# Gated delta-rule layer, then sliding-window sink attention, each with layer norm

A Trainium2 kernel in raw Bass, and a series of changes to it. Each change is traced through the code, then its result is given.

Each engine has its own instruction stream, and explicit semaphores order every exchange between them. `PLANS` gives one sorted event list per pipeline stage, which PE, ACT and DVE walk in the same order: PE projects 64 groups into PSUM banks 0 and 1 as three products of high and low parts, while heads pass through token transposes (T), decay matrices (M), block inverse levels (L) and a chunk scan (A, B, C). ACT makes the high parts, evacuates groups and runs the table functions; DVE makes the low parts and the elementwise products; SP issues most of the loads and stores. An output stage with layer norm follows, then 32 attention units in which logits, softmax, value products and output gates are interleaved, and a second output stage.

## The inputs

The reference program's inputs, by name, type and shape:

~~~text
x: float32 [1, 1024, 1024]
a_w_in: float32 [1, 1024, 4112]
a_conv: float32 [1, 4, 3072]
a_a_log: float32 [1, 8]
a_dt_bias: float32 [1, 8]
a_norm_g: float32 [1, 128]
a_w_out: float32 [1, 1024, 1024]
b_w_in: float32 [1, 1024, 2304]
b_sinks: float32 [1, 16]
b_w_out: float32 [1, 1024, 1024]
c_w_in: float32 [0, 1024, 4112]
c_f_bias: float32 [0, 16]
c_q_norm: float32 [0, 64]
c_k_norm: float32 [0, 64]
c_w_out: float32 [0, 1024, 1024]
d_w_in: float32 [0, 1024, 4112]
d_conv: float32 [0, 4, 1024]
d_gate_bias: float32 [0, 16]
d_norm_g: float32 [0, 128]
d_w_out: float32 [0, 1024, 1024]
ln_g: float32 [2, 1024]
ln_b: float32 [2, 1024]
~~~

## The kernel

This version passes the check below. Parts that the changes do not touch are left out, as marked.

~~~python
from contextlib import ExitStack
import numpy as np
import concourse.bass as bass
from concourse import mybir
F32 = mybir.dt.float32
F32R = mybir.dt.float32r
ALU = mybir.AluOpType
ACT = mybir.ActivationFunctionType
P = 128
SEQ = 1024
DM = 1024
NT = SEQ // P
NK = DM // P
HALF = 512
ALPHA = float(4 ** 0.25)
EPS = 1e-6
LN_EPS = 1e-5
NEG = -1e30
GH = 8
CONV_K = 4
QKV_TILES = 3 * GH
TILES = QKV_TILES + GH
GDN_IN = 4112
GATE_COL = 128 * TILES
QKV_GROUPS = 2 * QKV_TILES
SH = 16
HD = 64
KVH = 2
SWA_Z0 = 1280
SCALE = HD ** -0.5
UNITS = SH // 4 * NT
WR = 9
SLICES = 2 * NK
TOKEN_BANKS = (0, 1, 6, 7)
PASSES = 3
GROUP = NK * PASSES
STEP = 3
AT_ROOTS, AT_SCALE, AT_OUT = 0.175, 0.185, 0.2
AT_TOKEN = (0.215, 0.25)
AT_MATRIX, AT_MATRIX_STEP = 0.29, 0.02
AT_BLOCKS, AT_INVERSE, AT_INVERSE_STEP = 0.4, 0.465, 0.02
AT_SCAN, AT_SCAN_STEP = 0.54, 0.026
LAST_BLOCKS, LAST_INVERSE, LAST_SCAN, LAST_SCAN_STEP = 0.21, 0.23, 0.32, 0.028
OUT_BANKS = (0, 2, 4, 0, 2, 0, 2, 0)
EARLY = (3, 6)
def slices_before(n, refill):
    if n < 4:
        return (2 * n, 2 * n + 1)
    if n == 4:
        return range(NK, WR)
    return range(WR, SLICES) if n == refill else ()
def plan(p):
    if p < GH:
        groups = list(range(6 * p, 6 * p + 6))
    elif p < GH + 2:
        groups = list(range(QKV_GROUPS + GH * (p - GH), QKV_GROUPS + GH * (p - GH + 1)))
    else:
        groups = []
    last = 2 * TILES - 2
    events = []
    for i, g in enumerate(groups):
        t0 = GROUP * i
        for q in range(0, GROUP, STEP):
            events.append((t0 + q, 0, ("mm", g, q)))
        end = t0 + GROUP - 0.5
        events.append((end, 1, ("end", g, 0)))
        if g % 2 == 0 and g // 2 + 1 < TILES:
            events.append((t0 + 4, 1, ("weights", g // 2 + 1, 0)))
            if g // 2 + 2 < TILES:
                events.append((t0 + 16, 1, ("fetch", g // 2 + 2, 0)))
        if g % 2 == 0 and g // 2 + 1 < TILES:
            events.append((t0 + 9, 1, ("low", g // 2 + 1, 0)))
        for k in range(5 if g < QKV_GROUPS else 2):
            if g < last:
                events.append((end + 0.2 + k * 4.2, 2, ("piece", g, k)))
            elif k == 0:
                events.append((end + 0.2, 2, ("piece", g, k)))
    span = GROUP * max(len(groups), 1)
    slots = []
    if 0 <= p - 3 < GH or 0 <= p - 2 < GH:
        slots += [(AT_ROOTS, ("OF", 0))]
    if 0 <= p - 3 < GH:
        slots += [(AT_SCALE, ("OS", 0)), (AT_OUT, ("OT", 0))]
    if p == GH + 2:
        slots += [(0.1 + 0.2 * k, ("W", k)) for k in range(EARLY[0])]
    if 0 <= p - 2 < GH:
        slots += [(AT_SCALE, ("VS", 0))]
    if 0 <= p - 1 < GH:
        slots += [(AT_TOKEN[i], ("T", i)) for i in range(2)]
        slots += [(AT_MATRIX + AT_MATRIX_STEP * c, ("M", c)) for c in range(NT + 1)]
    for r in (p - 3, p - 2):
        if 0 <= r < GH:
            blocks, inverse, scan, step = (AT_BLOCKS, AT_INVERSE, AT_SCAN, AT_SCAN_STEP) if r < GH - 1 else \
                                          (LAST_BLOCKS, LAST_INVERSE, LAST_SCAN, LAST_SCAN_STEP)
            items = [(blocks, ("X", 0))] + [(inverse + AT_INVERSE_STEP * i, ("L", i)) for i in range(4)]
            items += [(scan + step * (3 * c + i), ("ABC"[i], c)) for c in range(NT) for i in range(3)]
            shift = p - 2 - r
            slots += [(at - shift, (n, c, r)) for at, (n, c) in items if 0 <= at - shift < 1]
    for at, item in slots:
        events.append((at * span, 3, (item + (0,))[:3]))
    events.sort(key=lambda e: (e[0], e[1]))
    out = [e[2] for e in events]
    if p == GH + 2:
        out += [("piece", last, 1), ("piece", last + 1, 1)]
    return out
PLANS = [plan(p) for p in range(GH + 3)]
class Link:
    def __init__(self, eng, sem):
        self.eng, self.sem, self.n = eng, sem, 0
    def next(self, ins):
        ins.then_inc(self.sem, 1)
        self.n += 1
    def wait(self):
        self.eng.wait_ge(self.sem, self.n)
def hybrid_trunk(nc, x, a_w_in, a_conv, a_a_log, a_dt_bias, a_norm_g, a_w_out, b_w_in, b_sinks, b_w_out,
                 ln_g, ln_b, rope_cos, rope_sin, out, stop=None):
    wa = a_w_in[0]
    wb = b_w_in[0]
    w_out = [a_w_out[0], b_w_out[0]]
    blocks_in = nc.dram_tensor("blocks_in", [2, NT * 4, 32, 32], F32).ap()
    blocks_out = nc.dram_tensor("blocks_out", [2, NT * 4, 32, 32], F32).ap()
    ctx = ExitStack()
    with ctx:
        def sem(name):
            return ctx.enter_context(nc.semaphore(name))
        taken = [0]
        def sbuf(stack, name, shape, dt=F32):
            taken[0] += -(-4 * int(np.prod(shape[1:])) // 32) * 32
            return stack.enter_context(nc.sbuf_tensor(name, shape, dt))
        ps = ctx.enter_context(nc.psum_tensor("ps", [P, 8, HALF], F32))
# ... lines 131 to 137 left out
        def head_buffers(odd, spare):
            for i in (1,) if odd else (0, 2):
                qT[i] = sbuf(st, f"qT{i}", [P, SEQ])
                kT[i] = sbuf(st, f"kT{i}", [P, SEQ])
            nT[odd] = sbuf(st, f"nT{odd}", [P, NT, P])
            if not spare:
                late_buffers(odd)
        def late_buffers(odd):
            k_dec[odd] = sbuf(st, f"k_dec{odd}", [P, NT, P])
            v_tok[odd] = sbuf(st, f"v_tok{odd}", [P, NT, P])
            aT[odd] = sbuf(st, f"aT{odd}", [P, NT, P])
# ... lines 149 to 301 left out
        L = []
# ... lines 303 to 344 left out
        def bank_free(eng, g):
            if g < 0:
                eng.wait_ge(s_gev, g + 3)
            elif g < QKV_GROUPS:
                eng.wait_ge(s_evac, g + 1)
            else:
                eng.wait_ge(s_zt, g - QKV_GROUPS + 1)
        def channel_tile(w):
            return (w % 3) * GH + w // 3 if w < QKV_TILES else w
        @block.sync
        def _(sp):
# ... lines 356 to 362 left out
            for h in range(GH):
                sp.wait_ge(s_m, NT * (h + 1))
                for b in range(4):
                    sp.dma_start(blocks_in[h % 2].rearrange("(c b) j i -> b j c i", b=4)[b],
# ... lines 367 to 379 left out
            def out_stage(i):
                s = L[i]
                for k in range(NK):
                    if i == 0 and k < 2:
                        sp.wait_ge(s_tr, 2 * GH)
                        sp.wait_ge(s_av, NT * (GH - 1))
                    if k >= 2:
                        sp.wait_ge(s["wolo"], k - 1)
                    sp.dma_start(wo_raw[:, k % 2, :], w_out[i][k * P:(k + 1) * P, :]).then_inc(s["wr"][k % 2], 16)
                sp.wait_ge(s["olo"], NK)
                sp.dma_start(lng[:, :], ln_g[i].partition_broadcast(P)).then_inc(s["params"], 16)
                sp.dma_start(lnb[:, :], ln_b[i].partition_broadcast(P)).then_inc(s["params"], 16)
                for t in range(NT):
                    if i == 0:
                        if t >= 2:
                            sp.wait_ge(s["yev"], 2 * (t - 1))
                        sp.dma_start(xres[:, t % 2, :], x[0, t * P:(t + 1) * P, :]).then_inc(s["x"][t % 2], 16)
                        if t == 3 or t == NT - 1:
                            b = t // 4
                            if b:
                                sp.wait_ge(q_kvlo, 1)
                            else:
                                sp.wait_ge(s_gated, 2 * GH)
                            sp.dma_start(kv_raw[:, :, :], wb_tiles[:, 4 * b:4 * b + 4, DM:DM + 2 * P])\
                              .then_inc(q_kvraw, 16)
                    else:
                        sp.wait_ge(s["ln"], t + 1)
                        sp.dma_start(out[0, t * P:(t + 1) * P, :], yr[:, t % 2, :]).then_inc(s["o"][t % 2], 16)
            out_stage(0)
            if stop == 0:
                sp.wait_ge(L[0]["ln"], NT)
                sp.dma_start(out[0].rearrange("(t p) n -> p t n", p=P), tok[:, :, :]).then_inc(s_out, 16)
                sp.wait_ge(s_out, 16)
                return
            sp.wait_ge(L[0]["y"], NT)
            sp.dma_start(cosr[:, :, :], rope_cos.rearrange("(t p) d -> p t d", p=P)).then_inc(q_small, 16)
# ... lines 416 to 478 left out
        def _(pe):
# ... lines 480 to 491 left out
            for w in range(QKV_TILES):
                buf = (qT[0], kT[0], qT[1])[w // 8]
                mm = pe.transpose(ps[:, 2, CONV_K * w:CONV_K * (w + 1)], buf[0:CONV_K, (w % 8) * P:(w % 8 + 1) * P],
                                  ident[0:CONV_K, 0:CONV_K])
            mm.then_inc(s_ctr, 1)
            pe.wait_ge(s_xlo, 2 * NT)
            def project(g, q):
                w, b = g // 2, g % 2
                if q == 0:
                    pe.wait_ge(s_whi, w + 2)
                    pe.wait_ge(s_wlo, w + 2)
                    if g >= 0:
                        bank_free(pe, g - 2)
                for i in range(q, q + STEP):
                    k, j = i // PASSES, i % PASSES
                    lhs = (w_hi, w_hi, w_lo)[j][w % 2]
                    rhs = (act_hi, act_lo, act_hi)[j]
                    mm = pe.matmul(ps[:, g % 2, :], lhs[:, k, :], rhs[:, k, HALF * b:HALF * (b + 1)],
                                   start=(i == 0), stop=(i == GROUP - 1))
                if q + STEP == GROUP:
                    mm.then_inc(s_group, 1)
            for g in (-2, -1):
                for q in range(0, GROUP, STEP):
                    project(g, q)
            pe.wait_ge(s_gev, 2)
            for c in range(NT):
                mm = pe.transpose(ps[:, 3, 16 * c:16 * (c + 1)], gates[:, c * P:(c + 1) * P], ident[0:16, 0:16])
            mm.then_inc(s_gtr, 1)
            pe.wait_ge(s_gd, 3)
            g_all = sc["g"][:, :, :].rearrange("p h c -> p (h c)")
            pe.matmul(ps[:, 3, 128:192], tri[:, :], g_all, start=True, stop=True)
            pe.matmul(ps[:, 3, 192:256], tri[:, P - 1:P].broadcast_to([P, P]), g_all,
                      start=True, stop=True).then_inc(s_gc, 1)
            def token_major(h, i):
                if i == 0:
                    pe.wait_ge(s_silu, 6 * (h + 1))
                    if h >= 1:
                        pe.wait_ge(s_m, NT * h)
                    if h >= 2:
                        pe.wait_ge(s_xl, 2 * (h - 1))
                        pe.wait_ge(s_otev, 2 * (h - 1))
                if 2 * h + i > 0:
                    pe.wait_ge(s_tev, 2 * h + i)
                    pe.wait_ge(s_sk, 4 * (2 * h + i))
                for bank, src in ((6, qT[h % 3]), (7, kT[h % 3]), (5, vT)):
                    for c in range(4):
                        mm = pe.transpose(ps[:, bank, c * P:(c + 1) * P],
                                          src[:, (4 * i + c) * P:(4 * i + c + 1) * P], ident[:, :])
                mm.then_inc(s_tr, 1)
            def scores(h, c):
                if c == 0:
                    pe.wait_ge(s_tev, 2 * h + 2)
                    pe.wait_ge(s_sk, NT * (h + 1))
                else:
                    pe.wait_ge(s_dp, NT * h + c)
                pe.matmul(ps[:, 7, 0:P], sc["g"][:, h, c:c + 1].broadcast_to([P, P]), tri[:, :],
                          start=True, stop=True).then_inc(s_gcr, 1)
                if c >= 2:
                    pe.wait_ge(s_m, NT * h + c - 1)
                bank = 5 + c % 2
                cut = slice(c * P, (c + 1) * P)
                pe.matmul(ps[:, bank, 0:P], kT[h % 3][:, cut], kT[h % 3][:, cut], start=True, stop=True)
                pe.matmul(ps[:, bank, P:2 * P], kT[h % 3][:, cut], qT[h % 3][:, cut],
                          start=True, stop=True).then_inc(s_kk, 1)
            def level(h, i):
                n = nT[h % 2]
                if i == 0:
                    pe.wait_ge(s_xr, h + 1)
                    pe.wait_ge(s_m, NT * min(h + 2, GH))
                    if h >= 1:
                        pe.wait_ge(s_otev, 2 * h)
                elif i == 1:
                    pe.wait_ge(s_ut, 2 * h + 1)
                elif i == 2:
                    pe.wait_ge(s_xl, 2 * h + 1)
                else:
                    pe.wait_ge(s_ut, 2 * h + 2)
# ... lines 569 to 588 left out
            def with_state(h, c):
                if c == 0:
                    return
                cut = slice(c * P, (c + 1) * P)
                pe.wait_ge(s_state, 7 * h + c)
                pe.wait_ge(s_o, NT * h + c)
                pe.matmul(ps[:, 2, 0:P], kT[h % 3][:, cut], state[:, :], start=True, stop=True).then_inc(s_ks, 1)
                if 7 * h + c - 1 > 0:
                    pe.wait_ge(s_oq, 7 * h + c - 1)
                pe.matmul(ps[:, 3, 0:P], qT[h % 3][:, cut], state[:, :], start=True, stop=True).then_inc(s_qs, 1)
            def solve(h, c):
                if c == 0:
                    pe.wait_ge(s_xl, 2 * h + 2)
                    pe.wait_ge(s_vs, h + 1)
                    rhs = v_tok[h % 2][:, 0, :]
                else:
                    pe.wait_ge(s_resid, 7 * h + c)
                    rhs = resid[:, :]
                if 7 * h + c > 0:
                    pe.wait_ge(s_oq, 7 * h + c)
                pe.matmul(ps[:, 3, P:2 * P], xT[:, c, :], rhs, start=True, stop=True).then_inc(s_y, 1)
            def update(h, c):
                pe.wait_ge(s_vnew, NT * h + c + 1)
                if c == 0 and h >= 1:
                    pe.wait_ge(s_o, NT * h)
                if c < NT - 1:
                    pe.matmul(ps[:, 4, 0:P], k_dec[h % 2][:, c, :], v_new[:, :], start=True, stop=True)\
                      .then_inc(s_su, 1)
                pe.matmul(ps[:, 2, P:2 * P], aT[h % 2][:, c, :], v_new[:, :], start=True, stop=True)\
                  .then_inc(s_av, 1)
            def transpose_out(h):
                pe.wait_ge(s_oscaled, h + 1)
                pe.wait_ge(s_m, NT * min(h + 2, GH))
                for b in range(2):
                    for c in range(4):
                        mm = pe.transpose(ps[:, 5 + b, c * P:(c + 1) * P], o_tok[:, 4 * b + c, :], ident[:, :])
                    mm.then_inc(s_ot, 1)
            for p, events in enumerate(PLANS):
                for kind, a, b in events:
                    if kind == "mm":
                        project(a, b)
                    elif kind == "T":
                        token_major(p - 1, a)
                    elif kind == "OT":
                        transpose_out(p - 3)
                    elif kind == "M" and a < NT:
                        scores(p - 1, a)
                    elif kind == "L":
                        level(b, a)
                    elif kind == "A":
                        with_state(b, a)
                    elif kind == "B":
                        solve(b, a)
                    elif kind == "C":
                        update(b, a)
            def project_step(n, k):
                bl, t = n // NT, n % NT
                w = (2 * P, HALF, HALF)[bl]
                sl = ((bl - 1) * NK + k) % WR
                hi, lo = (kv_hi[:, k, :], kv_lo[:, k, :]) if bl == 0 else (ws_hi[:, sl, :], ws_lo[:, sl, :])
                if k == 0:
# ... lines 650 to 654 left out
                    if n >= 4:
                        pe.wait_ge(q_rope, n - 3)
                if bl >= 1 and t == 0:
                    pe.wait_ge(q_lo, (bl - 1) * NK + k + 1)
                for j in range(PASSES):
# ... lines 660 to 664 left out
            def project_tokens(n):
                for k in range(NK):
                    mm = project_step(n, k)
                mm.then_inc(q_group, 1)
            def out_stage(i):
                s = L[i]
                def turn(t):
                    pe.wait_ge(s["ln"], t + 1)
                    for b in range(2):
                        n = 2 * t + b
                        if n >= 4:
                            pe.wait_ge(s["xlo"], n - 3)
                        elif n >= 2:
                            pe.wait_ge(s["yev"], 6)
                        for k in range(4):
                            mm = pe.transpose(ps[:, 4 + (n + 2) % 4, k * P:(k + 1) * P],
                                              tok[:, t, (4 * b + k) * P:(4 * b + k + 1) * P], ident[:, :])
                        mm.then_inc(s["xtr"], 1)
                before = (None, None, None, 0, 1, 3, 4, 5)
                def step(t, k):
                    for half in range(2):
                        for j in range(PASSES):
                            lhs = (act_hi, act_hi, act_lo)[j]
                            rhs = (wo_hi, wo_lo, wo_hi)[j][k]
                            mm = pe.matmul(ps[:, OUT_BANKS[t] + half, :], lhs[:, k, t * P:(t + 1) * P],
                                           rhs[:, HALF * half:HALF * (half + 1)],
                                           start=(k == 0 and j == 0), stop=(k == NK - 1 and j == PASSES - 1))
                    if k == NK - 1:
                        mm.then_inc(s["y"], 1)
# ... lines 694 to 714 left out
            def turn_tokens(n):
                pe.wait_ge(q_rope, n + 1)
                if n >= 2:
                    pe.wait_ge(q_tev, n - 1)
                for c in range(2 if n < NT else 4):
                    mm = pe.transpose(ps[:, 2 + n % 2, c * P:(c + 1) * P], qr[:, n % 2, c * P:(c + 1) * P], ident[:, :])
                mm.then_inc(q_tr, 1)
# ... lines 722 to 738 left out
            def logits(u):
                jj, n = u // NT, u % NT
                if u >= 1:
                    pe.wait_ge(s_logit, u)
                for i in range(4):
                    r = 64 * (i % 2)
                    mm = pe.matmul(ps[:, 2 + i % 2, 256 * (i // 2):256 * (i // 2 + 1)],
                                   bT[r:r + 64, 2 * jj + i // 2, n * P:(n + 1) * P],
                                   kd[r:r + 64, jj // 2, n * P:(n + 2) * P], start=True, stop=True)
                mm.then_inc(s_s, 1)
# ... lines 749 to 763 left out
            def turn_probs(u):
                pe.wait_ge(s_norm, u + 1)
                for w, done in ((0, s_pe0), (1, s_pe1)):
                    if u >= 1:
                        pe.wait_ge(done, u)
                    for i in range(4):
                        mm = pe.transpose(ps[:, 4 + w, i * P:(i + 1) * P], logit[:, u % 2, i, w * P:(w + 1) * P],
                                          ident[:, :])
                    mm.then_inc(s_pt, 1)
# ... lines 773 to 795 left out
        def _(act):
            own = Link(act, s_act)
            def fetch(w):
                if w >= 0:
                    act.wait_ge(s_wlo, w + 1)
                if w < 0:
                    act.dma_start(w_raw[:, :, 0:16], wa_tiles[:, :, GATE_COL:GDN_IN]).then_inc(s_wraw, 16)
                else:
                    c0 = P * channel_tile(w)
                    act.dma_start(w_raw[:, :, :], wa_tiles[:, :, c0:c0 + P]).then_inc(s_wraw, 16)
            def high(w):
                act.wait_ge(s_wraw, 16 * (w + 2))
                if w >= 1:
                    act.wait_ge(s_group, 2 * w)
                act.activation(w_hi[w % 2][:, :, :], w_raw[:, :, :], ACT.Copy).then_inc(s_whi, 1)
# ... lines 811 to 836 left out
            def evacuate(g):
                b = g % 2
                act.wait_ge(s_group, g + 3)
                if g >= QKV_GROUPS:
                    if g == QKV_GROUPS:
                        act.wait_ge(s_silu, QKV_GROUPS)
                    else:
                        act.wait_ge(s_zt, g - QKV_GROUPS)
                    act.activation(th[:, :], ps[:, b, :], ACT.Tanh, scale=0.5).then_inc(s_zth, 1)
                    return
# ... lines 847 to 854 left out
            def gate_tanh(g):
                act.wait_ge(s_tap, g + 1)
                if g:
                    act.wait_ge(s_silu, g)
                act.activation(th[:, :], conv[:, :], ACT.Tanh).then_inc(s_th, 1)
            def token_major(h, i):
                act.wait_ge(s_tr, 2 * h + i + 1)
                if h >= 2:
                    act.wait_ge(s_av, NT * (h - 1))
                for q in range(4):
                    c = 4 * i + q
                    if NT * h + c:
                        act.wait_ge(s_sq, NT * h + c)
                    act.activation(sq_junk[:, 0, :], ps[:, 6, q * P:(q + 1) * P], ACT.Square,
                                   accum_out=sc["ssq"][:, h, c:c + 1]).then_inc(s_sq, 1)
                act.activation(v_tok[h % 2][:, 4 * i:4 * i + 4, :],
                               ps[:, 5, :].rearrange("p (c q) -> p c q", c=4), ACT.Copy).then_inc(s_tev, 1)
                act.wait_ge(s_kd, 2 * h + i + 1)
                for q in range(4):
                    c = 4 * i + q
                    if NT * h + c:
                        act.wait_ge(s_sk, NT * h + c)
                    act.activation(sq_junk[:, 1, :], ps[:, 7, q * P:(q + 1) * P], ACT.Square,
                                         accum_out=sc["ssk"][:, h, c:c + 1]).then_inc(s_sk, 1)
            def squares(h, c):
                act.wait_ge(s_o, NT * h + c + 1)
                if NT * h + c >= 2:
                    act.wait_ge(s_sso, NT * h + c - 1)
                act.activation(sso_junk[:, c % 2, :], o_tok[:, c, :], ACT.Square, accum_out=sc["sso"][:, h, c:c + 1])\
                   .then_inc(s_sso, 1)
            def high_out(i, k):
                if i == 0:
                    act.wait_ge(s_group, 2 * TILES + 2)
                    act.wait_ge(s_gated, 2 * (k + 1))
                else:
                    act.wait_ge(z_group, 2 * NK)
                    act.wait_ge(s_bg, k + 1)
                act.activation(act_hi[:, k, :], (tok, bT)[i][:, k, :], ACT.Copy).then_inc(L[i]["ohi"], 1)
            def high_wo(i, k):
                act.wait_ge(L[i]["wr"][k % 2], 16 * (k // 2 + 1))
                if k == 1 and i == 0:
                    act.wait_ge(s_av, NT * GH)
                elif k == 1:
                    act.wait_ge(s_pv, UNITS)
                act.activation(wo_hi[k][:, :], wo_raw[:, k % 2, :], ACT.Copy).then_inc(L[i]["wohi"], 1)
            for p, events in enumerate(PLANS):
                h, o = p - 1, p - 3
                for kind, a, b in events:
# ... lines 903 to 923 left out
                    elif kind == "OT":
                        for q in range(2):
                            act.wait_ge(s_ot, 2 * o + q + 1)
                            act.activation(tok[:, o, HALF * q:HALF * (q + 1)], ps[:, 5 + q, :], ACT.Copy)\
                               .then_inc(s_otev, 1)
                    elif kind == "M":
                        if a < NT:
                            act.wait_ge(s_dp, NT * h + a + 1)
                            act.activation(decay[a % 2][:, :], decay[a % 2][:, :], ACT.Exp).then_inc(s_dt, 1)
                    elif kind == "L" and a == 0:
                        act.wait_ge(s_lv, 4 * r + 1)
                        src = ps[:, 6, 0:256].rearrange("p (c j) -> p c j", c=NT)
                        act.activation(uT[32:64, :, 0:32], src[32:64], ACT.Copy)
                        act.activation(uT[96:128, :, 0:32], src[96:128], ACT.Copy).then_inc(s_ut, 1)
                    elif kind == "L" and a == 2:
                        act.wait_ge(s_lv, 4 * r + 3)
# ... lines 940 to 959 left out
                def high_x(t):
                    for b in range(2):
                        n = 2 * t + b
                        act.wait_ge(s["xtr"], n + 1)
                        act.activation(act_hi[:, 4 * b:4 * b + 4, t * P:(t + 1) * P],
                                       ps[:, 4 + (n + 2) % 4, :].rearrange("p (k q) -> p k q", k=4), ACT.Copy)\
                           .then_inc(s["xhi"], 1)
# ... lines 967 to 980 left out
            def high_slice(n):
                act.wait_ge(q_raw[n % 2], 16 * (n // 2 + 1))
                if n >= WR:
                    act.wait_ge(q_slice, n - WR + 1)
                act.activation(ws_hi[:, n % WR, :], ws_raw[:, n % 2, :], ACT.Copy).then_inc(q_hi, 1)
            for n in range(3 * NT):
                bl, t = n // NT, n % NT
# ... lines 988 to 998 left out
            def high_gate(j):
                act.wait_ge(z_rawd, 16 * (j + 1))
                if j >= 2:
                    act.wait_ge(z_group, 2 * (j - 1))
                act.activation(z_hi[j % 2][:, :, :], z_raw[:, :, :], ACT.Copy).then_inc(z_his, 1)
            high_gate(0)
            for u in range(UNITS + 2):
                if u < UNITS:
                    act.wait_ge(s_neg, u + 1)
                    for i in range(4):
                        act.activation(logit[:, u % 2, i, :], logit[:, u % 2, i, :], ACT.Exp,
                                       bias=sm["neg"][:, u % 2, i:i + 1], accum_out=sm["sum"][:, u % 2, i:i + 1])
                    act.activation(sm["sink"][:, u % 2, :], sm["off"][:, u % 2, :], ACT.Exp).then_inc(s_e, 1)
                if 1 <= u <= UNITS:
                    v = u - 1
                    act.wait_ge(s_pt, 2 * v + 1)
                    if v >= 2:
                        act.wait_ge(s_pv, v - 1)
                    act.activation(prob[:, v % 2, 0], ps[:, 4, :].rearrange("p (i q) -> p i q", i=4), ACT.Copy)\
                       .then_inc(s_pe0, 1)
                if u < UNITS and u % 2:
                    g = u // 2
                    act.wait_ge(z_group, g + 1)
                    if g:
                        act.wait_ge(z_t, g)
                    act.activation(zt[:, :], ps[:, g % 2, :], ACT.Tanh, scale=0.5).then_inc(z_th, 1)
                if u % 4 == 1 and u // 4 + 1 < NK:
                    high_gate(u // 4 + 1)
                if u == UNITS - 1:
                    high_wo(1, 0)
                elif u >= UNITS:
                    for k in range(3 * (u - UNITS), 3 * (u - UNITS) + 3):
                        high_out(1, k)
            out_stage(1)
        @block.vector
        def _(dve):
            own = Link(dve, s_dve)
            def low(w):
                dve.wait_ge(s_whi, w + 2)
                dve.tensor_tensor(w_lo[w % 2][:, :, :], w_raw[:, :, :], w_hi[w % 2][:, :, :].bitcast(F32),
                                  ALU.subtract).then_inc(s_wlo, 1)
            low(-1)
            for n in range(2 * NT):
                dve.wait_ge(s_xhi, n + 1)
                t, b = n // 2, n % 2
                cut = (slice(None), slice(4 * b, 4 * b + 4), slice(t * P, (t + 1) * P))
                dve.tensor_tensor(act_lo[cut], ps[:, 4 + n % 4, :].rearrange("p (k q) -> p k q", k=4),
                                  act_hi[cut].bitcast(F32), ALU.subtract).then_inc(s_xlo, 1)
            low(0)
            dve.wait_ge(s_ctr, 1)
            dve.tensor_scalar(convw[:, :, :], ps[:, 2, 0:CONV_K * QKV_TILES].rearrange("p (w k) -> p k w", k=CONV_K),
                              0.5, None, ALU.mult).then_inc(s_cw, 1)
            own.next(dve.tensor_scalar(norm_g[:, :], norm_g[:, :], 0.5, None, ALU.mult))
            dve.wait_ge(s_gtr, 1)
            lg = ps[:, 3, 0:P].rearrange("p (c j) -> p j c", c=NT)
# ... lines 1054 to 1078 left out
            def piece(g, k):
                w, b = g // 2, g % 2
                if g >= QKV_GROUPS:
                    zacc = xs[:, b, CONV_K - 1:]
                    z = g - QKV_GROUPS
                    if k == 0:
                        dve.wait_ge(s_zth, z + 1)
                        dve.wait_ge(s_tap, QKV_GROUPS)
                        if z >= 2:
                            dve.wait_ge(s_gated, z - 1)
                        dve.scalar_tensor_tensor(zacc, th[:, :], 1.0, ps[:, b, :], ALU.add, ALU.mult).then_inc(s_zt, 1)
                    else:
                        dve.wait_ge(s_zt, z + 1)
                        dve.wait_ge(s_otev, 2 * (z // 2) + 2)
                        dst = tok[:, z // 2, HALF * b:HALF * (b + 1)]
                        dve.scalar_tensor_tensor(dst, zacc, norm_g[:, 0:1], dst, ALU.mult, ALU.mult)\
# ... lines 1095 to 1126 left out
            def scalars(h):
                dve.wait_ge(s_sk, NT * (h + 1))
                dve.tensor_scalar(sc["rk"][:, h, :], sc["ssk"][:, h, :], EPS, None, ALU.add).then_inc(s_ak, 1)
                dve.wait_ge(s_ak, h + 1)
                own.next(dve.tensor_scalar(sc["ssk"][:, h, :], sc["ssk"][:, h, :], EPS, None, ALU.add))
                own.wait()
                own.next(dve.reciprocal(sc["ssk"][:, h, :], sc["ssk"][:, h, :]))
                own.next(dve.tensor_scalar(sc["aq"][:, h, :], sc["ssq"][:, h, :], EPS, P * EPS, ALU.add, ALU.mult))
                own.wait()
                own.next(dve.tensor_tensor(sc["cj"][:, h, :], sc["ssk"][:, h, :], sc["beta"][:, h, :], ALU.mult))
                own.wait()
                own.next(dve.tensor_scalar(sc["ncj"][:, h, :], sc["cj"][:, h, :], -1.0, None, ALU.mult))
            def exponents(h, c):
                dve.wait_ge(s_gcr, NT * h + c + 1)
                if NT * h + c >= 2:
                    dve.wait_ge(s_m, NT * h + c - 1)
                dve.scalar_tensor_tensor(decay[c % 2][:, :], ps[:, 7, 0:P], sc["gc"][:, h, c:c + 1], causal[:, :],
                                         ALU.subtract, ALU.min).then_inc(s_dp, 1)
            def matrices(h, c):
                dve.wait_ge(s_dt, NT * h + c + 1)
                dve.wait_ge(s_kk, NT * h + c + 1)
                bank = 5 + c % 2
                if c == 0:
                    own.wait()
                own.next(dve.scalar_tensor_tensor(nT[h % 2][:, c, :], ps[:, bank, 0:P], sc["ncj"][:, h, c:c + 1],
                                                  decay[c % 2][:, :], ALU.mult, ALU.mult))
                dve.tensor_tensor(aT[h % 2][:, c, :], ps[:, bank, P:2 * P], decay[c % 2][:, :], ALU.mult)\
                   .then_inc(s_m, 1)
            def low_out(i, k):
                dve.wait_ge(L[i]["ohi"], k + 1)
                dve.tensor_tensor(act_lo[:, k, :], (tok, bT)[i][:, k, :], act_hi[:, k, :].bitcast(F32), ALU.subtract)\
                   .then_inc(L[i]["olo"], 1)
            def low_wo(i, k):
                dve.wait_ge(L[i]["wohi"], k + 1)
                if k == NK - 1:
                    dve.wait_ge((s_gated, s_bg)[i], (2 * GH, NK)[i])
                dve.tensor_tensor(wo_lo[k][:, :], wo_raw[:, k % 2, :], wo_hi[k][:, :].bitcast(F32), ALU.subtract)\
                   .then_inc(L[i]["wolo"], 1)
            for p, events in enumerate(PLANS):
                h, o = p - 1, p - 3
                for kind, a, b in events:
# ... lines 1168 to 1216 left out
                    elif kind == "L" and a == 1:
# ... lines 1218 to 1220 left out
                        dve.tensor_copy(xT[64:96, :, 96:128], src[64:96])
                        dve.tensor_copy(xr[32:64, :, 0:32], src[32:64]).then_inc(s_xl, 1)
                    elif kind == "L" and a == 3:
                        dve.wait_ge(s_lv, 4 * r + 4)
                        dve.tensor_copy(xT[0:64, :, 64:128], ps[0:64, 7, :].rearrange("p (c j) -> p c j", c=NT))\
                           .then_inc(s_xl, 1)
                    elif kind == "A" and a >= 1:
                        dve.wait_ge(s_ks, 7 * r + a)
# ... lines 1229 to 1248 left out
            def out_stage(i):
# ... lines 1250 to 1256 left out
                def low_x(t):
                    for b in range(2):
                        n = 2 * t + b
                        dve.wait_ge(s["xhi"], n + 1)
                        cut = (slice(None), slice(4 * b, 4 * b + 4), slice(t * P, (t + 1) * P))
                        dve.tensor_tensor(act_lo[cut], ps[:, 4 + (n + 2) % 4, :].rearrange("p (k q) -> p k q", k=4),
                                          act_hi[cut].bitcast(F32), ALU.subtract).then_inc(s["xlo"], 1)
                dve.wait_ge(s["params"], 32)
                for t in range(NT):
# ... lines 1266 to 1289 left out
                    own.wait()
                    dve.tensor_scalar(mv[:, q, 2:3], mv[:, q, 1:2], LN_EPS, None, ALU.add).then_inc(s["st"], 1)
                    dve.wait_ge(s["sqrt"], t + 1)
                    own.next(dve.reciprocal(mv[:, q, 3:4], mv[:, q, 3:4]))
# ... lines 1294 to 1309 left out
            def low_slice(n):
                dve.wait_ge(q_hi, n + 1)
                dve.tensor_tensor(ws_lo[:, n % WR, :], ws_raw[:, n % 2, :], ws_hi[:, n % WR, :].bitcast(F32),
                                  ALU.subtract).then_inc(q_lo, 1)
            dve.wait_ge(q_small, 48)
            for n in range(3 * NT):
# ... lines 1316 to 1322 left out
                w = heads * HD
                bank = TOKEN_BANKS[n % 4]
                src = ps[:, bank, 0:w].rearrange("p (h d) -> p h d", h=heads)
                a = rot[:, 0, 0:w].rearrange("p (h d) -> p h d", h=heads)
                b = rot[:, 1, 0:w].rearrange("p (h d) -> p h d", h=heads)
# ... lines 1328 to 1330 left out
                if n:
                    dve.wait_ge(q_rope, n)
                own.next(dve.tensor_tensor(a, src, cs, ALU.mult))
                own.next(dve.tensor_tensor(b[:, :, 0:HD // 2], src[:, :, HD // 2:HD], lo_sin, ALU.mult))
                own.next(dve.tensor_tensor(b[:, :, HD // 2:HD], src[:, :, 0:HD // 2], hi_sin, ALU.mult))
                if bl == 0:
                    own.next(dve.tensor_copy(vv[:, t + 1, :], ps[:, bank, P:2 * P]))
                own.wait()
                if bl == 0:
                    dst = qr[:, n % 2, 0:2 * w].rearrange("p (h e d) -> p h e d", h=KVH, e=2)
                    own.next(dve.tensor_tensor(dst[:, :, 0, :], a, b, ALU.add))
                    dve.tensor_tensor(dst[:, :, 1, :], a, b, ALU.add).then_inc(q_rope, 1)
                else:
                    dve.tensor_tensor(qr[:, n % 2, :].rearrange("p (h d) -> p h d", h=heads), a, b, ALU.add)\
                       .then_inc(q_rope, 1)
            def low_gate(j):
                dve.wait_ge(z_his, j + 1)
                dve.tensor_tensor(z_lo[j % 2][:, :, :], z_raw[:, :, :], z_hi[j % 2][:, :, :].bitcast(F32),
                                  ALU.subtract).then_inc(z_los, 1)
            low_gate(0)
            dve.wait_ge(q_c, 6)
            for u in range(UNITS + 2):
                if u < UNITS:
                    jj, n, q = u // NT, u % NT, u % 2
                    dve.wait_ge(s_s, u + 1)
                    if u >= 2:
                        dve.wait_ge(s_pt, 2 * (u - 1))
                        dve.wait_ge(s_neg, u - 1)
                    for i in range(4):
                        head = 4 * jj + i
                        ins = dve.tensor_tensor_reduce(logit[:, q, i, :],
                                                       ps[:, 2 + i % 2, 256 * (i // 2):256 * (i // 2 + 1)],
                                                       window[:, min(n, 1), :], SCALE, sinks[:, head:head + 1],
                                                       ALU.add, ALU.max, sm["max"][:, q, i:i + 1])
                        if i == 3:
# ... lines 1366 to 1369 left out
                    dve.wait_ge(s_logit, u + 1)
                    own.next(dve.tensor_scalar(sm["neg"][:, q, :], sm["max"][:, q, :], -1.0, None, ALU.mult))
                    dve.tensor_tensor(sm["off"][:, q, :], sinks[:, 4 * jj:4 * jj + 4], sm["max"][:, q, :],
                                      ALU.subtract).then_inc(s_neg, 1)
                if 1 <= u <= UNITS:
                    v = u - 1
                    q = v % 2
# ... lines 1377 to 1379 left out
                    dve.tensor_copy(prob[:, q, 1], ps[:, 5, :].rearrange("p (i q) -> p i q", i=4)).then_inc(s_pe1, 1)
                if u < UNITS:
                    q = u % 2
                    dve.wait_ge(s_e, u + 1)
# ... lines 1384 to 1389 left out
                    for i in range(4):
                        ins = dve.tensor_scalar(logit[:, q, i, :], logit[:, q, i, :], sm["rden"][:, q, i:i + 1], None,
                                                ALU.mult)
                        if i == 3:
                            ins.then_inc(s_norm, 1)
                        else:
                            own.next(ins)
                if u >= 2:
                    v = u - 2
                    jj, n = v // NT, v % NT
                    dve.wait_ge(s_pv, v + 1)
                    dve.tensor_copy(bT[:, 2 * jj:2 * jj + 2, n * P:(n + 1) * P],
                                    ps[:, 6 + v % 2, 0:256].rearrange("p (a q) -> p a q", a=2)).then_inc(s_ob, 1)
                    if n == NT - 1:
                        dve.wait_ge(s_ob, v + 1)
                        dve.wait_ge(z_t, 4 * (jj + 1))
                        for i in range(2):
                            dve.scalar_tensor_tensor(bT[:, 2 * jj + i, :], zg[:, i, :], 0.5, bT[:, 2 * jj + i, :],
                                                     ALU.mult, ALU.mult).then_inc(s_bg, 1)
                if u < UNITS and u % 2:
                    g = u // 2
                    j, b = g // 2, g % 2
                    dve.wait_ge(z_th, g + 1)
                    if j >= 2:
                        dve.wait_ge(s_bg, 2 * (j // 2))
                    dve.scalar_tensor_tensor(zg[:, j % 2, HALF * b:HALF * (b + 1)], zt[:, :], 1.0, ps[:, g % 2, :],
                                             ALU.add, ALU.mult).then_inc(z_t, 1)
                if u % 4 == 1 and u // 4 + 1 < NK:
                    low_gate(u // 4 + 1)
                if u == UNITS - 1:
                    low_wo(1, 0)
                elif u >= UNITS:
                    for k in range(3 * (u - UNITS), 3 * (u - UNITS) + 3):
                        low_out(1, k)
            out_stage(1)
_INS = ["x", "a_w_in", "a_conv", "a_a_log", "a_dt_bias", "a_norm_g", "a_w_out", "b_w_in", "b_sinks", "b_w_out",
        "ln_g", "ln_b"]
def rope_tables():
    half = HD // 2
    inv = np.float32(10000.0) ** (-np.arange(half, dtype=np.float32) / np.float32(half))
    ang = np.arange(SEQ, dtype=np.float32)[:, None] * inv[None, :]
    cos, sin = np.cos(ang), np.sin(ang)
    return (np.concatenate([cos, cos], axis=1).astype(np.float32),
            np.concatenate([-sin, sin], axis=1).astype(np.float32))
def kernel(**inputs):
# ... lines 1435 to 1440 left out
    for name, a in named:
        arrays[f"in_{name}"] = a
        args.append(nc.dram_tensor(f"in_{name}", a.shape, mybir.dt.from_np(a.dtype), kind="ExternalInput").ap())
    args.append(nc.dram_tensor("out_0", (1, SEQ, DM), F32, kind="ExternalOutput").ap())
# ... lines 1445 to 1448 left out
~~~

## The check

Each version is built for the chip and then run in the instruction-level simulator with its race detector on. The run must end, and the outputs must be finite and agree with the reference within bounds. A version can fail by a data race (a PSUM bank conflict among them), a semaphore race, a deadlock, NaN or inf, wrong values, a read of memory that it has not written, or a refusal by the build. The simulator fills memory that was never written with NaN and refuses most reads of bytes that still belong to an earlier tile.

## Change 1, to the kernel above

~~~diff
--- before.py
+++ after.py
@@ -36,24 +36,28 @@
 GROUP = NK * PASSES
 STEP = 3
 AT_ROOTS, AT_SCALE, AT_OUT = 0.175, 0.185, 0.2
+AT_VALUES = 0.27
 AT_TOKEN = (0.215, 0.25)
 AT_MATRIX, AT_MATRIX_STEP = 0.29, 0.02
 AT_BLOCKS, AT_INVERSE, AT_INVERSE_STEP = 0.4, 0.465, 0.02
 AT_SCAN, AT_SCAN_STEP = 0.54, 0.026
 LAST_BLOCKS, LAST_INVERSE, LAST_SCAN, LAST_SCAN_STEP = 0.21, 0.23, 0.32, 0.028
+GATE_SPLIT = 8
 OUT_BANKS = (0, 2, 4, 0, 2, 0, 2, 0)
 EARLY = (3, 6)
 def slices_before(n, refill):
-    if n < 4:
+    if n < 2:
         return (2 * n, 2 * n + 1)
-    if n == 4:
-        return range(NK, WR)
+    if n < WR - 2:
+        return (n + 2,)
     return range(WR, SLICES) if n == refill else ()
 def plan(p):
     if p < GH:
         groups = list(range(6 * p, 6 * p + 6))
-    elif p < GH + 2:
-        groups = list(range(QKV_GROUPS + GH * (p - GH), QKV_GROUPS + GH * (p - GH + 1)))
+    elif p == GH:
+        groups = list(range(QKV_GROUPS, QKV_GROUPS + GATE_SPLIT))
+    elif p == GH + 1:
+        groups = list(range(QKV_GROUPS + GATE_SPLIT, 2 * TILES))
     else:
         groups = []
     last = 2 * TILES - 2
@@ -517,23 +521,29 @@
             for c in range(NT):
                 mm = pe.transpose(ps[:, 3, 16 * c:16 * (c + 1)], gates[:, c * P:(c + 1) * P], ident[0:16, 0:16])
             mm.then_inc(s_gtr, 1)
+            for q in range(0, GROUP, STEP):
+                project(0, q)
             pe.wait_ge(s_gd, 3)
             g_all = sc["g"][:, :, :].rearrange("p h c -> p (h c)")
             pe.matmul(ps[:, 3, 128:192], tri[:, :], g_all, start=True, stop=True)
             pe.matmul(ps[:, 3, 192:256], tri[:, P - 1:P].broadcast_to([P, P]), g_all,
                       start=True, stop=True).then_inc(s_gc, 1)
             def token_major(h, i):
+                n = 2 * h + i
                 if i == 0:
                     pe.wait_ge(s_silu, 6 * (h + 1))
-                    if h >= 1:
-                        pe.wait_ge(s_m, NT * h)
-                    if h >= 2:
-                        pe.wait_ge(s_xl, 2 * (h - 1))
-                        pe.wait_ge(s_otev, 2 * (h - 1))
-                if 2 * h + i > 0:
-                    pe.wait_ge(s_tev, 2 * h + i)
-                    pe.wait_ge(s_sk, 4 * (2 * h + i))
-                for bank, src in ((6, qT[h % 3]), (7, kT[h % 3]), (5, vT)):
+                if i == 0 and h >= 2:
+                    pe.wait_ge(s_xl, 2 * (h - 1))
+                if n:
+                    pe.wait_ge(s_sk, 4 * n)
+                for bank, src in ((7, kT[h % 3]), (5, vT), (6, qT[h % 3])):
+                    if bank == 5:
+                        if i == 0 and h >= 1:
+                            pe.wait_ge(s_m, NT * h)
+                        if n:
+                            pe.wait_ge(s_tev, n)
+                    if i == 0 and h >= 2 and bank != 7:
+                        pe.wait_ge(s_otev, 2 * (h - 2) + bank - 4)
                     for c in range(4):
                         mm = pe.transpose(ps[:, bank, c * P:(c + 1) * P],
                                           src[:, (4 * i + c) * P:(4 * i + c + 1) * P], ident[:, :])
@@ -625,7 +635,7 @@
                     mm.then_inc(s_ot, 1)
             for p, events in enumerate(PLANS):
                 for kind, a, b in events:
-                    if kind == "mm":
+                    if kind == "mm" and a > 0:
                         project(a, b)
                     elif kind == "T":
                         token_major(p - 1, a)
@@ -1022,7 +1032,7 @@
                     if g:
                         act.wait_ge(z_t, g)
                     act.activation(zt[:, :], ps[:, g % 2, :], ACT.Tanh, scale=0.5).then_inc(z_th, 1)
-                if u % 4 == 1 and u // 4 + 1 < NK:
+                if u % 4 == 2 and u // 4 + 1 < NK:
                     high_gate(u // 4 + 1)
                 if u == UNITS - 1:
                     high_wo(1, 0)
@@ -1347,6 +1357,9 @@
                 dve.wait_ge(z_his, j + 1)
                 dve.tensor_tensor(z_lo[j % 2][:, :, :], z_raw[:, :, :], z_hi[j % 2][:, :, :].bitcast(F32),
                                   ALU.subtract).then_inc(z_los, 1)
+            def apply_gate(j):
+                dve.scalar_tensor_tensor(bT[:, j, :], zg[:, j % 2, :], 0.5, bT[:, j, :], ALU.mult, ALU.mult)\
+                   .then_inc(s_bg, 1)
             low_gate(0)
             dve.wait_ge(q_c, 6)
             for u in range(UNITS + 2):
@@ -1403,18 +1416,20 @@
                     if n == NT - 1:
                         dve.wait_ge(s_ob, v + 1)
                         dve.wait_ge(z_t, 4 * (jj + 1))
-                        for i in range(2):
-                            dve.scalar_tensor_tensor(bT[:, 2 * jj + i, :], zg[:, i, :], 0.5, bT[:, 2 * jj + i, :],
-                                                     ALU.mult, ALU.mult).then_inc(s_bg, 1)
+                        apply_gate(2 * jj)
+                    if v == UNITS - 1:
+                        apply_gate(2 * jj + 1)
+                    elif n == 1 and v > 1:
+                        apply_gate(2 * jj - 1)
                 if u < UNITS and u % 2:
                     g = u // 2
                     j, b = g // 2, g % 2
                     dve.wait_ge(z_th, g + 1)
                     if j >= 2:
-                        dve.wait_ge(s_bg, 2 * (j // 2))
+                        dve.wait_ge(s_bg, j - 1)
                     dve.scalar_tensor_tensor(zg[:, j % 2, HALF * b:HALF * (b + 1)], zt[:, :], 1.0, ps[:, g % 2, :],
                                              ALU.add, ALU.mult).then_inc(z_t, 1)
-                if u % 4 == 1 and u // 4 + 1 < NK:
+                if u % 4 == 2 and u // 4 + 1 < NK:
                     low_gate(u // 4 + 1)
                 if u == UNITS - 1:
                     low_wo(1, 0)
~~~

The change issues group 0's projection before the `s_gd` wait, reorders the transposes and waits of `token_major`, respreads the slice loads, moves `high_gate` and `low_gate` one unit later, and defers every odd `apply_gate` but the last. Two things are to be checked: whether bank 7's last read by `exponents` is ordered before `token_major` overwrites it, and whether each deferred `apply_gate` reads `zg` before its slot is rewritten.

`exponents(h - 1, 7)` reads bank 7 in plan `h` and ends in `.then_inc(s_dp, 1)`. `token_major(h, 0)` now writes bank 7 ahead of its `s_m` wait. Before it, at time 0 of plan `h + 1`, PE runs `project(6h + 6, 0)`, which waits `pe.wait_ge(s_whi, w + 2)` with `w` = 3h + 3. That tile's `weights` event stands at 96 + 4 = 100 of plan `h`. ACT's M event 7 stands at 0.43 × 144 = 61.92 of the same plan and waits `act.wait_ge(s_dp, NT * h + a + 1)`, which is 8h for that head. ScalarE's queue is strict FIFO by the Trainium skill's PSUM page, so the `s_whi` count implies that the read is complete.

DVE applies gates 0 to 5 at `u` = 9, 11, 17, 19, 25, 27, and gates 6 and 7 at 33. Gates 2 to 7 begin writing `zg` at `u` = 9, 13, 17, 21, 25, 29, later in the loop body than `apply_gate`, behind `dve.wait_ge(s_bg, j - 1)`. Gate `j` reuses the slot of gate `j - 2`, whose application is increment `j - 1`. Each read therefore finishes first.

Verdict: it passes the check.

Result: the version passed the check.

## Change 2, on top of change 1

~~~diff
--- before.py
+++ after.py
@@ -36,13 +36,12 @@
 GROUP = NK * PASSES
 STEP = 3
 AT_ROOTS, AT_SCALE, AT_OUT = 0.175, 0.185, 0.2
-AT_VALUES = 0.27
 AT_TOKEN = (0.215, 0.25)
 AT_MATRIX, AT_MATRIX_STEP = 0.29, 0.02
 AT_BLOCKS, AT_INVERSE, AT_INVERSE_STEP = 0.4, 0.465, 0.02
 AT_SCAN, AT_SCAN_STEP = 0.54, 0.026
 LAST_BLOCKS, LAST_INVERSE, LAST_SCAN, LAST_SCAN_STEP = 0.21, 0.23, 0.32, 0.028
-GATE_SPLIT = 8
+GATE_SPLIT = 6
 OUT_BANKS = (0, 2, 4, 0, 2, 0, 2, 0)
 EARLY = (3, 6)
 def slices_before(n, refill):
@@ -529,21 +528,17 @@
             pe.matmul(ps[:, 3, 192:256], tri[:, P - 1:P].broadcast_to([P, P]), g_all,
                       start=True, stop=True).then_inc(s_gc, 1)
             def token_major(h, i):
-                n = 2 * h + i
                 if i == 0:
                     pe.wait_ge(s_silu, 6 * (h + 1))
-                if i == 0 and h >= 2:
-                    pe.wait_ge(s_xl, 2 * (h - 1))
-                if n:
-                    pe.wait_ge(s_sk, 4 * n)
-                for bank, src in ((7, kT[h % 3]), (5, vT), (6, qT[h % 3])):
-                    if bank == 5:
-                        if i == 0 and h >= 1:
-                            pe.wait_ge(s_m, NT * h)
-                        if n:
-                            pe.wait_ge(s_tev, n)
-                    if i == 0 and h >= 2 and bank != 7:
-                        pe.wait_ge(s_otev, 2 * (h - 2) + bank - 4)
+                    if h >= 1:
+                        pe.wait_ge(s_m, NT * h)
+                    if h >= 2:
+                        pe.wait_ge(s_xl, 2 * (h - 1))
+                        pe.wait_ge(s_otev, 2 * (h - 1))
+                if 2 * h + i > 0:
+                    pe.wait_ge(s_tev, 2 * h + i)
+                    pe.wait_ge(s_sk, 4 * (2 * h + i))
+                for bank, src in ((6, qT[h % 3]), (7, kT[h % 3]), (5, vT)):
                     for c in range(4):
                         mm = pe.transpose(ps[:, bank, c * P:(c + 1) * P],
                                           src[:, (4 * i + c) * P:(4 * i + c + 1) * P], ident[:, :])
@@ -1419,7 +1414,7 @@
                         apply_gate(2 * jj)
                     if v == UNITS - 1:
                         apply_gate(2 * jj + 1)
-                    elif n == 1 and v > 1:
+                    elif n == 0 and v:
                         apply_gate(2 * jj - 1)
                 if u < UNITS and u % 2:
                     g = u // 2
~~~

The change sets `GATE_SPLIT` to 6, restores the earlier transpose order and waits of `token_major`, removes the unused `AT_VALUES`, and applies each deferred odd gate one unit sooner. Two things are to be checked: whether every `s_otev` and `s_gated` wait in `piece` is satisfiable under the uneven plans, and whether `apply_gate(2 * jj - 1)` at `n == 0` keeps `s_bg` in step with reuse of `zg`.

Plan 8 now holds `z` 0 to 5 and plan 9 holds `z` 6 to 15. A `k == 1` piece waits `dve.wait_ge(s_otev, 2 * (z // 2) + 2)`, so it needs OT of head `z // 2`, which lies at 0.2 of plan `z // 2 + 3`. Plan 8 needs heads 0 to 2, turned in plans 3 to 5. In plan 9 the latest is head 6: OT at 0.2 × 240 = 48, first needed by `z` = 12 at 171.9. `z` 14 and 15 need head 7, turned in plan 10, whose list ends with those two pieces. The `s_gated` wait of `z - 1` needs the `k == 1` piece of `z - 2`: `z` = 7 needs one that closes plan 8, and `z` = 15 at 239.7 needs one at 195.9. Every producer stands earlier in the shared list.

Gates 1, 3 and 5 are applied at `u` = 10, 18, 26, after gates 0, 2 and 4 at 9, 17, 25. Slot 1 is rewritten from `u` = 13, 21, 29 behind `s_bg` counts 2, 4, 6, which those applications supply. Slot 0 is rewritten at 9, 17, 25 behind 1, 3, 5.

Verdict: it passes the check.

Result: the version passed the check.

## Change 3, on top of change 2

~~~diff
--- before.py
+++ after.py
@@ -36,12 +36,13 @@
 GROUP = NK * PASSES
 STEP = 3
 AT_ROOTS, AT_SCALE, AT_OUT = 0.175, 0.185, 0.2
+AT_VALUES = 0.27
 AT_TOKEN = (0.215, 0.25)
 AT_MATRIX, AT_MATRIX_STEP = 0.29, 0.02
 AT_BLOCKS, AT_INVERSE, AT_INVERSE_STEP = 0.4, 0.465, 0.02
 AT_SCAN, AT_SCAN_STEP = 0.54, 0.026
 LAST_BLOCKS, LAST_INVERSE, LAST_SCAN, LAST_SCAN_STEP = 0.21, 0.23, 0.32, 0.028
-GATE_SPLIT = 6
+GATE_SPLIT = 8
 OUT_BANKS = (0, 2, 4, 0, 2, 0, 2, 0)
 EARLY = (3, 6)
 def slices_before(n, refill):
@@ -87,7 +88,7 @@
     if p == GH + 2:
         slots += [(0.1 + 0.2 * k, ("W", k)) for k in range(EARLY[0])]
     if 0 <= p - 2 < GH:
-        slots += [(AT_SCALE, ("VS", 0))]
+        slots += [(AT_VALUES, ("VS", 0))]
     if 0 <= p - 1 < GH:
         slots += [(AT_TOKEN[i], ("T", i)) for i in range(2)]
         slots += [(AT_MATRIX + AT_MATRIX_STEP * c, ("M", c)) for c in range(NT + 1)]
@@ -397,7 +398,7 @@
                         if t >= 2:
                             sp.wait_ge(s["yev"], 2 * (t - 1))
                         sp.dma_start(xres[:, t % 2, :], x[0, t * P:(t + 1) * P, :]).then_inc(s["x"][t % 2], 16)
-                        if t == 3 or t == NT - 1:
+                        if (t == 3 or t == NT - 1) and stop is None:
                             b = t // 4
                             if b:
                                 sp.wait_ge(q_kvlo, 1)
@@ -1414,7 +1415,7 @@
                         apply_gate(2 * jj)
                     if v == UNITS - 1:
                         apply_gate(2 * jj + 1)
-                    elif n == 0 and v:
+                    elif n == 1 and v > 1:
                         apply_gate(2 * jj - 1)
                 if u < UNITS and u % 2:
                     g = u // 2
~~~

The change moves the `VS` event to `AT_VALUES`, returns `GATE_SPLIT` to 8, skips the `kv_raw` loads when `stop` is set, and applies each deferred odd gate at `n == 1`. Two things are to be checked: whether `VS` at its new place still precedes everything in the engines' queues that depends on `s_vs`, and whether `apply_gate(2 * jj - 1)` reads its `zg` slot before that slot is rewritten.

`solve(h, 0)` holds PE at `pe.wait_ge(s_vs, h + 1)`. Its B slot for head `r` lies in plan `r + 2` at 0.54 + 0.026 = 0.566, or at 0.32 + 0.028 = 0.348 for head 7. VS for the same head lies in the same plan at 0.27, so it is ahead of B in the shared event list. The T events at 0.215 and 0.25 now come before VS. ACT's `token_major` there waits `act.wait_ge(s_av, NT * (h - 1))`, which needs the scan of head `h - 2`. That head's VS stood one plan earlier and its last C is at 0.138, so T needs no VS that follows it.

Gates 1, 3 and 5 are applied at `v` = 9, 17, 25, that is `u` = 11, 19, 27. Their slot is rewritten by gates 3, 5 and 7 from `u` = 13, 21, 29, behind `dve.wait_ge(s_bg, j - 1)`, counts 2, 4 and 6. Gates 0, 2 and 4 go first, at `u` = 9, 17 and 25, so gates 1, 3 and 5 are increments 2, 4 and 6. Each slot is read before its rewrite.

Verdict: it passes the check.

Result: the version passed the check.

## Change 4, to the kernel above

~~~diff
--- before.py
+++ after.py
@@ -625,7 +625,7 @@
                     mm.then_inc(s_ot, 1)
             for p, events in enumerate(PLANS):
                 for kind, a, b in events:
-                    if kind == "mm":
+                    if kind == "mm" and a > 0:
                         project(a, b)
                     elif kind == "T":
                         token_major(p - 1, a)
@@ -1022,7 +1022,7 @@
                     if g:
                         act.wait_ge(z_t, g)
                     act.activation(zt[:, :], ps[:, g % 2, :], ACT.Tanh, scale=0.5).then_inc(z_th, 1)
-                if u % 4 == 1 and u // 4 + 1 < NK:
+                if u % 4 == 2 and u // 4 + 1 < NK:
                     high_gate(u // 4 + 1)
                 if u == UNITS - 1:
                     high_wo(1, 0)
~~~

The change makes the tensor engine's plan loop skip `mm` events of group 0 and moves the ACT engine's `high_gate` calls from `u % 4 == 1` to `u % 4 == 2`. Two things are to be checked: whether group 0 is still projected and counted in `s_group`, and whether `low_gate`'s wait on `z_his` can be met before ACT needs a later `s_neg`.

Group 0's only projection was in the plan loop, and `if kind == "mm" and a > 0:` skips it. `s_group` then counts groups -2, -1, 1, 2 and so on, one short from there. `evacuate(6)` waits `act.wait_ge(s_group, g + 3)`, nine, and the ninth increment is now the end of group 7. In plan 1 ACT's event for the end of group 6 is at 23.5, T 0 at 30.96, T 1 at 36, and group 7's last step on PE at 45. PE runs `token_major(0, 0)`, then stops in `token_major(0, 1)` at `pe.wait_ge(s_tev, 2 * h + i)` for one increment. That increment belongs to ACT's `token_major(0, 0)`, queued behind `evacuate(6)`. ACT waits for group 7, and group 7 waits behind PE's T 1: the circle is closed.

A second fault lies in the gates. DVE's `low_gate(1)` at `u` = 1 waits for `z_his` 2, but ACT's `high_gate(1)` at `u` = 2 comes after `act.wait_ge(s_neg, u + 1)`, which needs DVE's unit 2. It belongs to the attention loop, which follows the plans, so the first circle is met first and the kernel stalls in plan 1.

Verdict: it deadlocks.

Result: the version deadlocked.

~~~text
DeadlockException: Deadlock detected!
simulate(): machine quiescent with 17 timeline(s) still parked — deadlock:
  core 0 I-10142: parked on SemWait { wait: SyncWait { sync_type: semaphore, id: 125, ant_name: Some("s_evac"), wait_mode: sem_ge_imm, wait_value: Some(7), wait_reg: None }, receive_overhead_ns: 11 }
  core 0 I-1691: parked on SemWait { wait: SyncWait { sync_type: semaphore, id: 138, ant_name: Some("s_tev"), wait_mode: sem_ge_imm, wait_value: Some(1), wait_reg: None }, receive_overhead_ns: 12 }
  core 0 I-331: parked on SemWait { wait: SyncWait { sync_type: semaphore, id: 148, ant_name: Some("s_pb"), wait_mode: sem_ge_imm, wait_value: Some(16), wait_reg: None }, receive_overhead_ns: 35 }
[cut]
~~~

## Change 5, to the kernel above

~~~diff
--- before.py
+++ after.py
@@ -523,17 +523,21 @@
             pe.matmul(ps[:, 3, 192:256], tri[:, P - 1:P].broadcast_to([P, P]), g_all,
                       start=True, stop=True).then_inc(s_gc, 1)
             def token_major(h, i):
+                n = 2 * h + i
                 if i == 0:
                     pe.wait_ge(s_silu, 6 * (h + 1))
-                    if h >= 1:
-                        pe.wait_ge(s_m, NT * h)
-                    if h >= 2:
-                        pe.wait_ge(s_xl, 2 * (h - 1))
-                        pe.wait_ge(s_otev, 2 * (h - 1))
-                if 2 * h + i > 0:
-                    pe.wait_ge(s_tev, 2 * h + i)
-                    pe.wait_ge(s_sk, 4 * (2 * h + i))
-                for bank, src in ((6, qT[h % 3]), (7, kT[h % 3]), (5, vT)):
+                if i == 0 and h >= 2:
+                    pe.wait_ge(s_xl, 2 * (h - 1))
+                if n:
+                    pe.wait_ge(s_sk, 4 * n)
+                for bank, src in ((7, kT[h % 3]), (5, vT), (6, qT[h % 3])):
+                    if bank == 5:
+                        if i == 0 and h >= 1:
+                            pe.wait_ge(s_m, NT * h)
+                        if n:
+                            pe.wait_ge(s_tev, n)
+                    if i == 0 and h >= 2 and bank != 7:
+                        pe.wait_ge(s_otev, 2 * (h - 2) + bank - 4)
                     for c in range(4):
                         mm = pe.transpose(ps[:, bank, c * P:(c + 1) * P],
                                           src[:, (4 * i + c) * P:(4 * i + c + 1) * P], ident[:, :])
~~~

The change reorders the transposes of `token_major` to banks 7, 5, 6 and places the `s_m`, `s_tev` and `s_otev` waits before the banks they are meant to guard. Two things are to be checked: whether the reads of bank 7 by `exponents` for the previous head are ordered before its overwrite without the `s_m` wait, and whether the per-bank `s_otev` counts cover `transpose_out`'s use of banks 5 and 6.

For head `h - 1`, the last read of bank 7 by `exponents` signals `s_dp` number 8h. ACT's M event 7, at 0.43 × 144 = 61.92 of plan `h`, waits for exactly that count with `act.wait_ge(s_dp, NT * h + a + 1)`. Later in the same ACT queue, at 96 + 4 = 100, comes the `weights` event for tile 3h + 3. PE opens plan `h + 1` with `project(6h + 6, 0)`, which waits `pe.wait_ge(s_whi, w + 2)` for that tile, and reaches T only at 0.215 of the span. ScalarE is strict FIFO by the Trainium skill's PSUM page, so the `s_dp` count had arrived before that `s_whi` increment. Bank 7 is free without `s_m`. Banks 5 and 6, read by `matrices`, are still written after `pe.wait_ge(s_m, NT * h)`.

`transpose_out(h - 2)` fills bank 5, then bank 6, and ACT evacuates them in that order with one `s_otev` increment each. The wait `2 * (h - 2) + bank - 4` gives 2(h - 2) + 1 before bank 5 and 2(h - 2) + 2 before bank 6. Each count is that bank's own evacuation.

Verdict: it passes the check.

Result: the version passed the check.

## Change 6, on top of change 1

~~~diff
--- before.py
+++ after.py
@@ -88,7 +88,7 @@
     if p == GH + 2:
         slots += [(0.1 + 0.2 * k, ("W", k)) for k in range(EARLY[0])]
     if 0 <= p - 2 < GH:
-        slots += [(AT_SCALE, ("VS", 0))]
+        slots += [(AT_VALUES, ("VS", 0))]
     if 0 <= p - 1 < GH:
         slots += [(AT_TOKEN[i], ("T", i)) for i in range(2)]
         slots += [(AT_MATRIX + AT_MATRIX_STEP * c, ("M", c)) for c in range(NT + 1)]
@@ -521,8 +521,6 @@
             for c in range(NT):
                 mm = pe.transpose(ps[:, 3, 16 * c:16 * (c + 1)], gates[:, c * P:(c + 1) * P], ident[0:16, 0:16])
             mm.then_inc(s_gtr, 1)
-            for q in range(0, GROUP, STEP):
-                project(0, q)
             pe.wait_ge(s_gd, 3)
             g_all = sc["g"][:, :, :].rearrange("p h c -> p (h c)")
             pe.matmul(ps[:, 3, 128:192], tri[:, :], g_all, start=True, stop=True)
~~~

The change moves the `VS` event from `AT_SCALE` to `AT_VALUES` and removes the `project(0, q)` loop ahead of the `s_gd` wait, leaving the plan loop's `a > 0` condition as it is. Two things are to be checked: whether group 0 is still projected into its bank and counted in `s_group`, and whether `VS` at its new place still precedes everything queued that depends on `s_vs`.

The version it starts from projects group 0 only in the loop ahead of `pe.wait_ge(s_gd, 3)`, since `if kind == "mm" and a > 0:` skips it in the plans. With the loop gone nothing projects group 0, and `s_group` counts -2, -1, 1, 2 and on. `evacuate(6)` waits `act.wait_ge(s_group, g + 3)`, nine, which now needs the end of group 7. In plan 1 the end event of group 6 is at 23.5, T 0 at 30.96, T 1 at 36 and group 7's last step at 45. PE passes T 0, and in `token_major(0, 1)`, with `n` = 1, it waits `pe.wait_ge(s_sk, 4 * n)`. Those four increments are ACT's squares of bank 7 for T 0, queued behind `evacuate(6)`. ACT waits for group 7, whose last step stands behind T 1 on PE, which waits for ACT. Neither can move.

VS moves to 0.27 of plan `r + 2`, ahead of the B slot at 0.566, or 0.348 for head 7, where `solve` waits on `s_vs`. That order holds, but the first VS is in plan 2 and the engines stop in plan 1.

Verdict: it deadlocks.

Result: the version deadlocked.

~~~text
DeadlockException: Deadlock detected!
simulate(): machine quiescent with 47 timeline(s) still parked — deadlock:
  core 0 I-10148: parked on SemWait { wait: SyncWait { sync_type: semaphore, id: 125, ant_name: Some("s_evac"), wait_mode: sem_ge_imm, wait_value: Some(7), wait_reg: None }, receive_overhead_ns: 11 }
  core 0 I-1691: parked on DeviceAcquire { device: Engine { engine: PE, component: WAIT_STAGE }, role: OTHER, parts: DeviceParts { mask: 65535, mode: 0 } }
  core 0 I-1691: parked on SemWait { wait: SyncWait { sync_type: semaphore, id: 137, ant_name: Some("s_sk"), wait_mode: sem_ge_imm, wait_value: Some(4), wait_reg: None }, receive_overhead_ns: 29 }
  core 0 I-1692: parked on DeviceAcquire { device: Engine { engine: PE, component: WAIT_STAGE }, role: OTHER, parts: DeviceParts { mask: 65535, mode: 0 } }
[cut]
~~~
